# A change to a kernel

A Trainium2 kernel in raw Bass. Each change is traced through the code before it is run; then its result is given, and at the end why.

## The inputs

From the reference program:

~~~python
D_MODEL = 1024
BATCH = 1
SEQ = 512
DEPTH = 2
EPS = 1e-6
HEAD_DIM = 64
Q_BLOCK = 128
LRU_WIDTH = 512
LRU_BLOCKS = 8
LRU_BLOCK = LRU_WIDTH // LRU_BLOCKS
CONV_WIDTH = 4
LRU_C = 8.0
NSA_HEADS = 8
NSA_KV_GROUPS = 2
NSA_HPG = NSA_HEADS // NSA_KV_GROUPS
CMP_LEN = 32
CMP_STRIDE = 16
CMP_HIDDEN = 128
SLC_LEN = 64
SLC_TOPN = 8
WIN = 512
FORCE_SCORE = 1e4
DSA_HEADS = 16
DSA_KV_HEADS = 2
DSA_HPG = DSA_HEADS // DSA_KV_HEADS
IDX_HEADS = 8
IDX_DIM = 64
IDX_TOPK_MAX = 256
D_FF = -(-8 * D_MODEL // (3 * 256)) * 256
NSA_Q = NSA_HEADS * HEAD_DIM
NSA_KV = NSA_KV_GROUPS * HEAD_DIM
IN0_SIZES = (LRU_WIDTH, LRU_WIDTH, NSA_Q, NSA_KV, NSA_KV, NSA_KV, NSA_KV, NSA_KV, NSA_KV, NSA_HEADS * 3)
IN0 = sum(IN0_SIZES)
MIX0 = LRU_WIDTH + NSA_Q
IN1_SIZES = (DSA_HEADS * HEAD_DIM, DSA_KV_HEADS * HEAD_DIM, DSA_KV_HEADS * HEAD_DIM, IDX_HEADS * IDX_DIM, IDX_DIM, IDX_HEADS)
IN1 = sum(IN1_SIZES)
MIX1 = DSA_HEADS * HEAD_DIM
A_WIDTH = D_MODEL // 2
CHUNK = 128
BLOCK = 128
def setup_inputs(seed=0):
    out = dict(first_inputs(seed))
    for name, value in second_inputs(seed + 1).items():
        if name != "x":
            out[name + "_2"] = value
    return out
def setup_inputs(seed=0):
    import zlib
    import numpy as np
    out = dict(_drawn_inputs(seed))
    spreads = {}
    factors = {'l0_norm_mix': 3.32,
     'l0_norm_ffn': 2.95,
     'l0_mod_b': 2.993,
     'l0_conv_b': 4.936,
     'l0_lru_ba': 8.0,
     'l0_lru_bx': 8.0,
     'l0_cmp_pe_k': 7.447,
     'l0_cmp_w1_k': 2.783,
     'l0_cmp_w2_k': 2.684,
     'l1_norm_mix': 3.877,
     'l1_norm_ffn': 2.92,
     'l1_mod_b': 4.042,
     'even_norm_g_2': 3.423,
     'even_b_in_2': 3.221,
     'even_v_ln_g_2': 8.0,
     'even_v_ln_b_2': 8.0,
     'even_b_s_2': 6.364,
     'even_conv_b_2': 3.26,
     'even_conv_ln_g_2': 16.002,
     'even_conv_ln_b_2': 16.433,
     'odd_norm_g_2': 8.0,
     'ffn_norm_g_2': 3.054,
     'ffn_conv_b_2': 3.133,
     'final_norm_g_2': 8.092}
    for name, (base, spread) in spreads.items():
        noise = np.random.default_rng([zlib.crc32(name.encode()), seed]).standard_normal(out[name].shape)
        drawn = base * np.exp(spread * noise) if base else spread * noise
        out[name] = jnp.asarray(drawn.astype(out[name].dtype))
    for name, factor in factors.items():
        out[name] = (out[name] * factor).astype(out[name].dtype)
    return out
~~~

## The kernel

This version passes the check below. Parts that the changes do not touch are left out, as marked.

~~~python
from contextlib import ExitStack
import numpy as np
import concourse.bass as bass
from concourse import mybir
F32 = mybir.dt.float32
F32R = mybir.dt.float32r
ALU = mybir.AluOpType
ACT = mybir.ActivationFunctionType
AX_X = mybir.AxisListType.X
P = 128
D = 1024
T = 512
# ... lines 13 to 52 left out
TAPS_WITH = {P_TAP + _n: taps for _n, taps in enumerate((2, 2, 2, 2, 2, 4, 2, 4, 4, 2))}
POOL_TAPS = sum(TAPS_WITH.values())
# ... lines 55 to 88 left out
SCORES_AHEAD = 3
PICKED_BEFORE, PICKED_FIRST = 30, 32
COLS = {}
# ... lines 92 to 102 left out
def build(nc, A):
    with ExitStack() as ctx:
# ... lines 105 to 112 left out
        def sem(name):
            return ctx.enter_context(nc.semaphore(name))
        bank = [ctx.enter_context(nc.psum_tensor(f"bank{n}", [P, 512], F32)) for n in range(8)]
# ... lines 116 to 165 left out
        first_mods = [sb(f"first_mods{n}", [P, 4, KB * P], at=at)
                      for n, at in enumerate((hx + 16 * 1024, gx, gx + 16 * 1024, vx))]
# ... lines 168 to 180 left out
        probT = s("probT", [P, 4, T], 16)
# ... lines 182 to 251 left out
        rope_landed = sem("rope_landed")
        small_landed = sem("small_landed")
        filled = sem("filled")
        hi_ready = sem("hi_ready")
        lo_ready = sem("lo_ready")
        panel_done = sem("panel_done")
        bank_free = sem("bank_free")
        mod_summed = sem("mod_summed")
        mod_used = sem("mod_used")
        csil_ready = sem("csil_ready")
        squares_ready = sem("squares_ready")
        squares_added = sem("squares_added")
        acc_ready = sem("acc_ready")
        two_added = sem("two_added")
        sums_ready = sem("sums_ready")
        root_ready = sem("root_ready")
        inverse_ready = sem("inverse_ready")
        scaled_ready = sem("scaled_ready")
        seven_ready = sem("seven_ready")
        eight_ready = sem("eight_ready")
        rstd_ready = sem("rstd_ready")
        t_ready = sem("t_ready")
        h_hi_ready = sem("h_hi_ready")
        h_lo_ready = sem("h_lo_ready")
        yout_ready = sem("yout_ready")
        yout_stored = sem("yout_stored")
        silu_ready = sem("silu_ready")
        cgate_ready = sem("cgate_ready")
        prod_ready = sem("prod_ready")
        f_hi_ready = sem("f_hi_ready")
        f_lo_ready = sem("f_lo_ready")
        score_ready = sem("score_ready")
        masked_ready = sem("masked_ready")
        exp_ready = sem("exp_ready")
        pt_done = sem("pt_done")
        pt_even = sem("pt_even")
        pt_odd = sem("pt_odd")
        pv_done = sem("pv_done")
        factor_ready = sem("factor_ready")
        weights_ready = sem("weights_ready")
        ot_hi = sem("ot_hi")
        ot_lo = sem("ot_lo")
        spexp = sem("spexp")
        conv_ready = sem("conv_ready")
        lgate_done = sem("lgate_done")
        lsig_ready = sem("lsig_ready")
        ltanh_ready = sem("ltanh_ready")
        lsqrt_ready = sem("lsqrt_ready")
        ldecay_ready = sem("ldecay_ready")
        agelu_ready = sem("agelu_ready")
        y_ready = sem("y_ready")
        y_hi = sem("y_hi")
        y_lo = sem("y_lo")
        hid_done = sem("hid_done")
        blocks_ready = sem("blocks_ready")
        hid_ready = sem("hid_ready")
        cmp_done = sem("cmp_done")
        cmp_ready = sem("cmp_ready")
        gate_done = sem("gate_done")
        gate_split = sem("gate_split")
        gate_sig = sem("gate_sig")
        gate_turned = sem("gate_turned")
        hid_turned = sem("hid_turned")
        hid_copied = sem("hid_copied")
        cs_added = sem("cs_added")
        scanned = sem("scanned")
        cs_done = sem("cs_done")
        cmax_ready = sem("cmax_ready")
        cexp_ready = sem("cexp_ready")
        cpt_done = sem("cpt_done")
        cpt_copied = sem("cpt_copied")
        cscaled = sem("cscaled")
        idx_done = sem("idx_done")
        ki_ready = sem("ki_ready")
# ... lines 326 to 358 left out
        def taps_beside(p):
            start = 1 + sum(n for q, n in TAPS_WITH.items() if q < p)
# ... lines 361 to 374 left out
        ADD_AT = [SQ_AT[r] - KB * (r > 0) - sum(q < r for q in LAST_BY_PE) for r in range(12)]
# ... lines 376 to 409 left out
        UNITS = (UNITS0, UNITS1, UNITS2)
        N_UNIT = len(UNITS0)
        N_STEP = 4 * KB
        assert all(len(units) == N_UNIT and sum(map(len, units)) == N_STEP for units in UNITS)
        STEP_AT = [[sum(map(len, units[:n])) for n in range(N_UNIT + 1)] for units in UNITS]
        def steps_of(run, n):
            out, off = [], 0
            for step, (i, c, br) in enumerate(UNITS[run][n], STEP_AT[run][n]):
# ... lines 418 to 421 left out
        def masked_count(run, n, w, b):
            at, size = STEP_AT[run][n], len(UNITS[run][n])
            return 2 * (N_STEP * run + at) + b * size + w + 1
# ... lines 425 to 442 left out
        EARLY = (2, 1, 2)
# ... lines 444 to 452 left out
        ENDED = ({4 + 5 * c: (c,) for c in range(4)},
                 {},
                 {5 * m + n: (2 * m + w,) for m in range(KB // 2) for w, n in enumerate((2, 4))})
        for _c in range(0, KB, 2):
            ENDED[1][2 * _c + 2] = ((_c, 0), (_c, 2))
            ENDED[1][2 * _c + 3] = ((_c + 1, 0), (_c + 1, 2))
            ENDED[1][2 * KB + _c // 2] = ((_c, 1),)
        OT_AT = [sum(len(parts) for of in ENDED[:run] for parts in of.values()) for run in range(3)]
        BANK_FREE = ({5 * c: c - 1 for c in range(2, 4)}, {}, {})
        for _c in range(2, KB):
            BANK_FREE[1][2 * (_c // 2 * 2) + _c % 2] = 2 * (_c - 1)
            BANK_FREE[2][5 * (_c // 2) + 2 * (_c % 2)] = _c - 1
        for _m in range(KB // 2):
            BANK_FREE[1][2 * KB + _m] = 2 * KB - 2 + _m
        def ended(run, n):
            return ENDED[run].get(n, ()) if n >= 0 else ()
        def events_until(run, n):
            return OT_AT[run] + sum(len(parts) for at, parts in ENDED[run].items() if at <= n)
        def out_part_of(run, part, of):
            if run != 1:
                return of[:, FIRST_OUT[run] + part, :]
            c, i = part
            if i == 1:
                return of[:, c:c + 2, P:2 * P]
            return of[:, c, P * i:P * i + (2 * P if i == 2 else P)]
        def bank_part_of(run, part):
            if run != 1:
                return bank[4 + part % 2][:, :]
            c, i = part
            if i == 1:
                return out_bank(1, 1, c)[:, 0:2 * P].rearrange("p (c t) -> p c t", c=2)
            return out_bank(1, i, c)[:, P * i:P * i + (2 * P if i == 2 else P)]
        def row_of(n, b, off, w):
            return prob[:, PROB_SLOT[n % PROB_STEPS], b, off:off + w]
        def out_landed(run, k):
            c = k - FIRST_OUT[run]
            last = max(n for n in ENDED[run] if any(part == c or run == 1 and part in ((c, 1), (c - 1, 1)) and part[0] // 2 == c // 2
                                                    for part in ENDED[run][n]))
# ... lines 491 to 504 stand in the diff
                if after is not None:
                    sp_.wait_ge(lo_ready, after)
                sp_.dma_start(raw[:, p % RING if slot is None else slot, :], A["panels"][p])\
                    .then_inc(raw_landed[p % RING if slot is None else slot], 16)
            def load_block(w, b, after=None):
                if after is not None:
                    sp_.wait_ge(mod_summed, after)
                sp_.dma_start(modraw[:, w, :], A["blocks"][b]).then_inc(mod_landed[w], 16)
            def load_first(n):
                sp_.dma_start(first_mods[n][:, :, :], A["first"][n]).then_inc(first_landed[n], 16)
            sp_.dma_start(cols[:, :], A["cols"]).then_inc(consts_landed, 16)
            sp_.dma_start(x[:, :, :], A["x"]).then_inc(x_landed, 16)
            load_first(0)
            for p in range(3):
                load_raw(p)
            for n in range(1, BATCHES):
                load_first(n)
            load_raw(3)
            for p in range(MOD_UNTIL):
                load_raw(p + RING, after=p + 1)
                if p in PAIR_AT:
                    m = PAIR_AT[p]
                    for w in range(2):
                        load_block(w, 2 * m + w, block_freed(m, w) if m else None)
            p_first = MOD_UNTIL + RING
            n = (N_PANELS - p_first) // 4
            with sp_.Fori(0, n) as it:
                for j in range(4):
                    load_raw(it * 4 + (p_first + j), (p_first + j) % RING, it * 4 + (p_first + j - RING + 1))
            for p in range(p_first + 4 * n, N_PANELS):
                load_raw(p, after=p - RING + 1)
        @block.gpsimd
        def _(pool):
# ... lines 538 to 548 left out
            def weights(run, n):
                steps = steps_of(run, n)
                pool.wait_ge(factor_ready, N_UNIT * run + n + 1)
# ... lines 552 to 557 left out
            def attention(run):
                for n in range(EARLY[run], N_UNIT):
# ... lines 560 to 608 left out
        def _(pe):
# ... lines 610 to 703 left out
            def column_sums_twice():
                pe.wait_ge(acc_ready, 5)
                for w, of in enumerate((acc, acc2)):
# ... lines 707 to 710 left out
            def ffn(layer, p0, r):
                f, p = FC * layer, p0
                up, down = UP_FROM[layer], DOWN_FROM[layer]
                for n, size in enumerate(PARTS):
                    begun = 0
                    if n == 0 and r in FOLDED:
                        panel(p, p % RING, *up, moving=(h_lo_ready, KB * H_OF[r]))
                        column_sums(r)
                        panel(p + 1, (p + 1) % RING, *up)
                        spread(r, bank[5], QB)
                        begun = 2
                    elif n == 0:
                        by_k(p, *up, KB * H_OF[r], range(KB))
                        panel(p + 3, (p + 3) % RING, *up)
                        begun = 4
                    panels(p + begun, 2 * size - begun, *up)
                    p += 2 * size
                    if layer == 1 and n == len(PARTS) - 1:
                        panels(p, KB, *down, size, moving=(f_lo_ready, f))
                    else:
                        two_first(p, *down, size, f)
                        panels(p + 2, KB - 2, *down, size)
                    p += KB
                    f += size
            def attention(run, p_out, last_panels=None):
                at = N_UNIT * run
                def scores(n):
                    if run == 0 and n == 0:
                        pe.wait_ge(bank_free, P_VS)
                        pe.wait_ge(cpt_copied, 2)
                    if run == 1 and n == 0:
                        pe.wait_ge(bank_free, P_Q1 + 1)
                        pe.wait_ge(relu_ready, 2 * len(INDEX))
                    if run == 1 and n == 1:
                        pe.wait_ge(v1t_ready, 1)
                    if n == EVICTED_FOR[run]:
# ... lines 747 to 754 stand in the diff
                                          k_of(run, i, c, br, b), start=True, stop=True)
                            if w == len(UNITS[run][n]) - 1:
# ... lines 757 to 767 stand in the diff
                    if n in BANK_FREE[run]:
                        pe.wait_ge(ot_lo, events_until(run, BANK_FREE[run][n]) if run == 1 else OT_AT[run] + BANK_FREE[run][n])
                    if run == 0 and n % 5 == 0:
                        c = n // 5
                        for b in range(2):
                            pe.matmul(out_bank(0, 0, c)[rows_of(b), :].rearrange("p (i t) -> p i t", i=QB),
                                      vdiag[:, 2 * (c % 2) + b, :], cpT[:, c // 2, :, :], start=True, stop=False)
                    pe.wait_ge(pt_even, at + n + 1)
                    pe.wait_ge(pt_odd, at + n + 1)
                    for _, off, i, c, br in steps_of(run, n):
                        out, to = out_bank(run, i, c), out_column(run, i, c)
                        for j in range(i + 1):
                            for b in range(2):
                                m = pe.matmul(out[rows_of(b), to:to + P], v_of(run, c, br, b, j),
                                              probT[:, 2 * (n % 2) + b, off + P * j:off + P * j + P],
                                              start=(run > 0 and j == 0), stop=(j == i and (run > 0 or n % 5 == 4)))
                    m.then_inc(pv_done, 1)
                def out_part(p, ks):
                    slot, (m_hi, m_lo) = p % RING, OUT_IN[run]
                    if ks[0] == 0:
                        pe.wait_ge(lo_ready, p + 1)
                        pe.wait_ge(bank_free, p - RING + 1)
                    for k in ks:
                        if k >= FIRST_OUT[run]:
                            pe.wait_ge(ot_lo, out_landed(run, k))
                        m = three(bank[slot][:, :], w_hi[:, slot, P * k:P * k + P], w_lo[:, slot, P * k:P * k + P],
                                  m_hi[:, k, :], m_lo[:, k, :], k == 0, k == KB - 1)
                    if ks[-1] == KB - 1:
                        m.then_inc(panel_done, 1)
                if last_panels is not None:
# ... lines 798 to 809 stand in the diff
                for p in (p_out, p_out + 1):
                    out_part(p, range(KB - 1))
                for p in (p_out, p_out + 1):
                    out_part(p, range(KB - 1, KB))
            pe.wait_ge(csil_ready, 1)
            spread_crow()
            pe.wait_ge(filled, 1)
            for n in range(KB // 2):
                pe.wait_ge(two_added, n + 1)
                for j in range(QB):
                    m = pe.matmul(bank[j][:, 0:1], sq0[:, 2 * n, P * j:P * j + P], ones[:, 0:1],
                                  start=(n == 0), stop=(n == KB // 2 - 1))
            m.then_inc(sums_ready, 1)
            spread(0, bank[5], QB)
            by_k(0, h_hi, h_lo, 0, (0, 1))
            first_block(2)
            by_k(0, h_hi, h_lo, 0, (2, 3))
            first_block(3)
            by_k(0, h_hi, h_lo, 0, (4, 5, 6, 7))
            def lru_gates(c):
                pe.wait_ge(conv_ready, c + 1)
                pe.wait_ge(lru_landed, 16)
                for w in range(2):
                    for b in range(2):
                        m = pe.matmul(bank[4 + w][HD * b:HD * b + HD, :], lruw[HD * b:HD * b + HD, w, c, :],
                                      xc[HD * b:HD * b + HD, c, :], start=True, stop=True)
                m.then_inc(lgate_done, 1)
            def hidden(kv):
                pe.wait_ge(w1_landed, 32)
                pe.wait_ge(blocks_ready, kv + 1)
                for l in range(CMP_STRIDE):
                    m = pe.matmul(bank[4][64 * kv:64 * kv + 64, 0:P], blocks[:, kv, l, :], w1[:, kv, l, :],
                                  start=(l == 0), stop=(l == CMP_STRIDE - 1))
                m.then_inc(hid_done, 1)
# ... lines 844 to 876 left out
            for p in range(3, P_VS):
# ... lines 878 to 883 left out
                elif p == 5:
                    pe.wait_ge(lsig_ready, 2)
                    gate_products()
                elif p == 6:
                    pe.wait_ge(gate_sig, 1)
                    hidden(1)
                elif p == 7:
                    pe.wait_ge(hid_ready, 2)
                    lru_gates(1)
                elif p == 8:
                    pe.wait_ge(lsig_ready, 4)
                    hidden_and_gates_turned()
                elif p == 9:
                    pe.wait_ge(hid_copied, 1)
                    second_layer()
                elif p == 10:
# ... lines 900 to 902 left out
                elif p == 11:
                    pe.wait_ge(cs_added, 1)
                    lru_gates(2)
                elif p == 12:
                    pe.wait_ge(lsig_ready, 6)
                    lru_gates(3)
                elif p == 14:
# ... lines 910 to 923 left out
            def index_scores(m):
# ... lines 925 to 927 left out
                elif m >= 2:
# ... lines 929 to 1063 left out
            for p in range(P_Q3, P_V3):
# ... lines 1065 to 1067 left out
                elif p == P_Q3 + 1:
# ... lines 1069 to 1080 left out
        def _(act):
            def split_hi(p, slot=None, landed=None):
# ... lines 1083 to 1089 left out
                act.activation(w_hi[:, slot, :], raw[:, slot, :], ACT.Copy).then_inc(hi_ready, 1)
# ... lines 1091 to 1108 left out
            def first_high():
                for k in range(KB):
# ... lines 1111 to 1123 left out
                    elif k >= 2:
# ... lines 1125 to 1134 left out
            def project_folded(p0, r):
                for n in range(KB):
                    act.wait_ge(bank_free, p0 + n + 1)
                    act.activation(FOLD_IN[r][0][:, n, :], x[:, n, :], ACT.Copy, scale=gain(r, n)).then_inc(h_hi_ready, 1)
# ... lines 1139 to 1144 left out
            def ffn(layer, p0, r):
                f, p = FC * layer, p0
                for part, size in enumerate(PARTS):
                    with act.Fori(0, size // 2) as it:
                        for a in range(2):
                            slot = (p + 2 * a) % RING
                            if layer < 2:
                                act.wait_ge(panel_done, it * 4 + (p + 2 * a + 1))
                                act.activation(silu[:, a, :], bank[slot][:, :], ACT.Silu).then_inc(silu_ready, 1)
                                split_hi_loop(it, p + 2 * a + RING)
                            else:
                                split_hi_loop(it, p + 2 * a + RING)
                                act.wait_ge(cgate_ready, it * 2 + (f + a + 1 - 2 * FC))
                                act.activation(silu[:, a, :], cgate[:, a, :], ACT.Silu).then_inc(silu_ready, 1)
                            act.wait_ge(prod_ready, it * 2 + (f + a + 1))
                            act.activation(DOWN_FROM[layer][0][:, it * 2 + a, :], prod[:, a, :], ACT.Copy).then_inc(f_hi_ready, 1)
                            split_hi_loop(it, p + 2 * a + 1 + RING)
                    p += 2 * size
                    f += size
                    if part < len(PARTS) - 1:
                        with act.Fori(0, KB // 4) as it:
                            for j in range(4):
                                split_hi_loop(it, p + j + RING)
                    elif layer in (0, 3):
                        project(p, r + 1)
                    else:
                        project_folded(p, 5 if layer == 1 else 8)
                    p += KB
            def exponentials(run, n):
                for b in range(2):
                    for w, (step, off, i, _, _) in enumerate(steps_of(run, n)):
                        u, row = stat_at(run, step, b), row_of(n, b, off, P * (i + 1))
                        act.wait_ge(masked_ready, masked_count(run, n, w, b))
                        act.activation(row, row, ACT.Exp, bias=stat[:, 0, u:u + 1], scale=-1.0,
                                       accum_out=stat[:, 1, u:u + 1]).then_inc(exp_ready, 1)
            def attention(run):
                at = N_UNIT * run
                def copy_even(n):
# ... lines 1183 to 1192 stand in the diff
                    act.activation(h_hi[:, of, :], ya[:, of, :], ACT.Copy).then_inc(y_hi, 1)
                def out_high(n):
                    for part in ended(run, n):
# ... lines 1196 to 1214 stand in the diff
            act.activation(csil[:, :], cols[:, COLS["c"]:COLS["c"] + KB], ACT.Silu).then_inc(csil_ready, 1)
            act.wait_ge(filled, 2)
            act.activation(sp[:, 1, :], sp[:, 0, :], ACT.Exp, scale=-1.0).then_inc(spexp, 1)
            act.wait_ge(x_landed, 16)
            for n in range(KB):
                act.activation(sq0[:, n, :], x[:, n, :], ACT.Square).then_inc(squares_ready, 1)
            act.activation(root[:, 6 * QB - 1:6 * QB], one, ACT.Sqrt)
            for p in range(3):
                split_hi(p)
            act.wait_ge(sums_ready, 1)
            for j in range(QB):
                m = act.activation(root[:, j:j + 1], bank[j][:, 0:1], ACT.Sqrt, bias=EPS, scale=1.0 / D)
            m.then_inc(root_ready, 1)
            first_high()
            act.wait_ge(h_lo_ready, KB)
            act.dma_start(lruw[:, :, :, :], A["lruw"]).then_inc(lru_landed, 16)
            act.dma_start(peT[:, :, :], A["pe"]).then_inc(pe_landed, 16)
            act.dma_start(w2[:, :, :], A["w2"]).then_inc(w1_landed, 16)
            act.dma_start(w1[:, :, :, :], A["w1"]).then_inc(w1_landed, 16)
            act.dma_start(w_small[:, :, 0:24], A["w_gates"]).then_inc(small_landed, 16)
            act.dma_start(cmask[:, :, :], A["cmask"]).then_inc(cmask_landed, 16)
            def copy_out(p):
                act.wait_ge(panel_done, p + 1)
                if p == P_Q0:
                    act.wait_ge(bank_free, P_Q0)
                if p < P_AGATE:
                    out = q0[:, p - P_Q0, :]
                elif p < P_KS:
                    out = ya[:, p - P_AGATE, :]
                else:
                    out = (ksT if p == P_KS else kwT)[:, :]
                act.activation(out, bank[p % RING][:, :], ACT.Copy).then_inc(bank_free, 1)
            def hidden_gelu(kv):
# ... lines 1248 to 1266 left out
            for p in range(P_OUT0):
                if p == 2:
                    act.wait_ge(small_landed, 16)
                    act.activation(wg_hi[:, :, :], w_small[:, :, :], ACT.Copy).then_inc(gate_split, 1)
                elif p == 3:
                    for half in range(2):
                        m = act.activation(crow[:, T * half:T * half + T], CROW[half][:, :], ACT.Copy)
                    m.then_inc(crow_ready, 1)
                elif p == 4:
                    hidden_gelu(0)
                elif p == 5:
                    lru_sigmoids(0)
                elif p == 6:
                    act.wait_ge(gate_done, 1)
                    act.activation(gT[0:24, :], bank[5][0:24, :], ACT.Sigmoid).then_inc(gate_sig, 1)
                elif p == 7:
                    hidden_gelu(1)
                    act.dma_start(mask[:, :, :], A["causal"]).then_inc(masks_landed, 16)
                elif p == 8:
                    lru_sigmoids(1)
                elif p == 9:
                    lru_decays((0, 1))
                elif p == 12:
# ... lines 1290 to 1292 left out
                elif p == 13:
                    lru_sigmoids(3)
                elif p == 14:
                    lru_decays((2, 3))
                elif p == 15:
                    act.wait_ge(cpt_done, 1)
                    for half in range(2):
                        act.activation(cpT[:, half, :, :], bank[4 + half][:, :].rearrange("p (i t) -> p i t", i=QB), ACT.Copy)\
# ... lines 1301 to 1306 left out
                if p == P_VS:
                    exponentials(0, 0)
                    exponentials(0, 1)
# ... lines 1310 to 1322 left out
            act.activation(wiT[HD:P, :], bank[P_KI % RING][HD:P, :], ACT.Copy).then_inc(ki_ready, 1)
            split_hi(P_KI + RING)
            split_hi(P_V1 + RING)
            def index_relu(n):
# ... lines 1327 to 1331 left out
                elif n >= 4:
                    act.wait_ge(idx_pool_added, n - IDX_HEADS - 3)
                act.activation(row, bank[4 + n % 4][:, 0:P * (i + 1)], ACT.Relu, scale=IDX_SCALE).then_inc(relu_ready, 1)
                if n >= IDX_HEADS:
                    act.drain()
                    act.activation(row, row, ACT.Copy, scale=small[:, i, hh:hh + 1]).then_inc(idx_scaled, 1)
# ... lines 1338 to 1340 left out
            for p in range(P_Q1, P_OUT1):
                if p == P_OUT1 - 1:
                    exponentials(1, 0)
# ... lines 1344 to 1346 left out
                act.activation(q1[:, p - P_Q1, :], bank[p % RING][:, :], ACT.Copy).then_inc(bank_free, 1)
                if p < P_OUT1 - 1:
                    split_hi(p + RING)
                if p == P_OUT1 - 2:
                    act.wait_ge(v1_turned, 1)
                    act.activation(v1t[:, :, :], bank[6][:, :].rearrange("p (j n) -> p j n", j=QB), ACT.Copy)\
# ... lines 1353 to 1369 left out
            act.activation(rb4[:, :], bank[5][:, :], ACT.Copy).then_inc(rb4_ready, 1)
            def make_taps(p):
                for k in taps_beside(p):
# ... lines 1373 to 1376 left out
                    act.activation(tapped[:, k % 2, :], pad[:, 1, k:k + T], ACT.Copy, scale=col("cconv", 4 * k + 1))\
                        .then_inc(tap_made, 1)
            for c in range(4):
# ... lines 1380 to 1389 left out
                if c == 1:
                    for k in range(PE_TAPS):
                        m = act.activation(diag(k), ident[:, :], ACT.Copy, scale=col("cconv", 4 * k + 3))
# ... lines 1393 to 1402 left out
            act.activation(cout[:, 3, :], bank[PE_TAP_BANK][:, :], ACT.Copy).then_inc(chunk3_ready, 1)
# ... lines 1404 to 1410 left out
            for c in range(4):
                act.wait_ge(y_ready, LC + c + 1)
                act.activation(h_hi[:, c, :], ysp[:, c % 2, :], ACT.Copy).then_inc(y_hi, 1)
# ... lines 1414 to 1429 left out
            for p in range(P_Q3, P_V3):
# ... lines 1431 to 1436 left out
                for half in range(4):
                    of = half ^ 1
                    m = act.activation(rot[32 * half:32 * half + 32, n % 2, :], bank[p % RING][32 * of:32 * of + 32, :],
                                       ACT.Copy)
# ... lines 1441 to 1444 left out
            for p in range(P_V3, P_OUT3):
                if p == P_OUT3 - 2:
                    exponentials(2, 0)
                    exponentials(2, 1)
# ... lines 1449 to 1460 left out
        def _(dve):
# ... lines 1462 to 1591 left out
            def ffn(layer, p0, r):
# ... lines 1593 to 1598 left out
                for part, size in enumerate(PARTS):
# ... lines 1600 to 1629 left out
                    if part < len(PARTS) - 1:
                        for n in range(KB):
                            sum_mods(p + n)
                            add_x(p + n, n, out_gate(layer, True, n))
                    elif layer in (0, 3):
                        project(layer, p, r + 1, True)
                    else:
                        project_folded(layer, p, 5 if layer == 1 else 8, True)
                    p += KB
            def masked(run, n, b):
                dve.wait_ge(score_ready, 2 * (N_UNIT * run + n) + b + 1)
                if n >= PROB_STEPS:
                    dve.wait_ge(pt_done, 2 * (N_UNIT * run + n - PROB_STEPS) + 2)
                for step, off, i, _, _ in steps_of(run, n):
                    w, u = P * (i + 1), stat_at(run, step, b)
                    dve.tensor_tensor_reduce(row_of(n, b, off, w), score_bank(run, n, b)[:, off:off + w], mask[:, i, 0:w],
                                             -SCALE, HIGHEST, ADD, ALU.min, stat[:, 0, u:u + 1])\
                        .then_inc(masked_ready, 1)
            def invert(run, n):
                steps = steps_of(run, n)
                u = stat_at(run, steps[0][0], 0)
                dve.wait_ge(exp_ready, masked_count(run, n, len(steps) - 1, 1))
                m = dve.reciprocal(stat[:, 2, u:u + 2 * len(steps)], stat[:, 1, u:u + 2 * len(steps)])
                if run == 0:
                    dve.drain()
                    for step, _, i, c, br in steps:
                        u = stat_at(run, step, 0)
                        gate = small[:, i, :].rearrange("p (b c n) -> p c n b", b=2, n=3)[:, c, br, :]
                        m = dve.tensor_tensor(stat[:, 2, u:u + 2], stat[:, 2, u:u + 2], gate, MUL)
                m.then_inc(factor_ready, 1)
            def attention(run, beside=None, times=0):
                at = N_UNIT * run
                until = 2 * KB - 1
                def copy_odd(n):
# ... lines 1664 to 1670 stand in the diff
                        dve.wait_ge(ot_hi, events_until(run, n))
# ... lines 1672 to 1699 stand in the diff
                own = COLS[("g0mix", "g0ffn", "g1mix", "g1ffn")[r]]
                dve.scalar_tensor_tensor(out=gains[:, KB * r:KB * r + KB], in0=modv[:, at:at + KB], scalar=1.0,
                                         in1=cols[:, own:own + KB], op0=ADD, op1=MUL)
                dve.drain()
            def sum_rows(n, ws):
                dve.wait_ge(first_landed[n], 16)
                for w in ws:
                    for half in range(2):
                        row = first_mods[n][:, w, T * half:T * half + T]
                        m = dve.scalar_tensor_tensor(out=row, in0=row, scalar=1.0, in1=CROW[half][:, :],
                                                     op0=MUL, op1=MUL, accum_out=modhalf[:, half, w:w + 1])
                if ws[-1] == 3:
                    m.then_inc(mod_summed, 1)
            def sum_pair(m, landed):
                for w in range(2):
                    dve.wait_ge(mod_landed[w], landed)
                    dve.scalar_tensor_tensor(out=modraw[:, w, :], in0=modraw[:, w, :], scalar=1.0, in1=crow[:, :],
                                             op0=MUL, op1=MUL, accum_out=modacc[:, w:w + 1]).then_inc(mod_summed, 1)
                dve.drain()
                at = COLS["modb"] + MOD_FIRST
                to, bias = (of.rearrange("p (n w) -> p n w", w=2)[:, m, :]
                            for of in (modv[:, MOD_FIRST:2 * MOD], cols[:, at:at + 2 * MOD - MOD_FIRST]))
                dve.tensor_tensor(to, modacc[:, :], bias, ADD)
                dve.drain()
            def sum_mods(p):
                if p in PAIR_AT:
                    m = PAIR_AT[p]
                    sum_pair(m, 16 * (m + 1))
            dve.memset(ones[:, :], 1.0)
            dve.memset(plain[:, 0:1], 1.0)
            dve.memset(plain[:, 1:2], 0.0)
            dve.drain()
            dve.sem_inc(filled, 1)
            lam = cols[:, COLS["lam"]:COLS["lam"] + LC]
# ... lines 1734 to 1765 left out
            def first_mod(n):
                dve.drain()
                biased, own = COLS["modb"], COLS["g0mix"]
                for w, at in enumerate((2 * n, 2 * n + 1, KB + 2 * n, KB + 2 * n + 1)):
# ... lines 1770 to 1776 left out
                for k in (2 * n, 2 * n + 1):
                    m = dve.tensor_scalar(gains[:, k:k + 1], modv[:, KB + k:KB + k + 1], 1.0, cols[:, own + k:own + k + 1], ADD, MUL)
# ... lines 1779 to 1898 left out
            for p in range(P_OUT0):
# ... lines 1900 to 1905 left out
                elif p == 2:
                    dve.wait_ge(gate_split, 1)
                    dve.tensor_tensor(wg_lo[:, :, :], w_small[:, :, :], wg_hi[:, :, :].bitcast(F32), SUB).then_inc(gate_split, 1)
                elif p == 9:
                    turned_copies()
                elif p == 10:
                    diagonals()
                elif p == 11:
                    compressed_max()
                elif p == 13:
# ... lines 1916 to 1922 left out
                elif p == P_VW:
                    invert(0, 0)
                    masked(0, 1, 0)
                    masked(0, 1, 1)
                    recurrence_gated(0)
                    invert(0, 1)
# ... lines 1929 to 1934 left out
                elif p == 10:
                    lru_scan(0)
                elif p == 12:
                    lru_scan(1)
                elif p == 14:
                    lru_scan(2)
                elif p == 15:
                    lru_scan(3)
                elif p == 16:
                    dve.wait_ge(masks_landed, 16)
                    masked(0, 0, 0)
                    masked(0, 0, 1)
# ... lines 1947 to 1999 left out
            for b in range(2):
                masked(1, 0, b)
# ... lines 2002 to 2004 left out
            invert(1, 0)
# ... lines 2006 to 2181 left out
            for p in range(P_V3 + 2, P_OUT3, 2):
                if p == P_OUT3 - 2:
                    for n in range(EARLY[2]):
                        for b in range(2):
                            masked(2, n, b)
                    invert(2, 0)
                    invert(2, 1)
# ... lines 2189 to 2206 left out
    g, u, out, at = panel_arrays(wg), panel_arrays(wu), [], 0
# ... lines 2208 to 2212 left out
def laid_out(a):
# ... lines 2214 to 2243 left out
    batches = [np.stack([by_row[b] if n < 2 or w else mods[b] for w, b in enumerate(of)]) for n, of in enumerate(first_of)]
# ... lines 2245 to 2273 left out
    for b in range(2):
        for w_, name in enumerate(("l0_lru_wa", "l0_lru_wx")):
# ... lines 2276 to 2312 left out
~~~

## The check

Each version is built for the chip and then run in the instruction-level simulator with its race detector on. The run must end, and the outputs must be finite and agree with the reference within bounds. A version can fail by a data race, a semaphore race, a deadlock, NaN or inf, wrong values, a read of memory that it has not written, or a refusal by the build. The simulator fills memory that was never written with NaN and refuses most reads of bytes that still belong to an earlier tile.

## Change 1, to the kernel above

~~~diff
--- before.py
+++ after.py
@@ -491,14 +491,19 @@
             return events_until(run, last)
         def odd_by_scalar(run, n):
             return run == 0 and n % 4 == 0 or run == 1 and n < N_UNIT // 2
-        SCORE_BANKS = ((6, 7, 0, 1),) * 3
+        BANK_PAIRS = ((6, 7), (0, 1), (2, 3))
         EVICTED_FOR = (3, 2, 3)
         SPLIT_BESIDE = ({10: P_OUT0 + 2, 13: P_OUT0 + 3}, {12: P_OUT1 + 3}, {10: P_OUT3 + 2, 13: P_OUT3 + 3})
         PROB_SLOT = (0, 2, 3, 1)
         def score_bank(run, n, b):
-            own = SCORE_BANKS[run]
-            fixed = max(EARLY[run], 1)
-            return bank[4 + b] if n < fixed else bank[own[(2 * (n - fixed) + b) % len(own)]]
+            if n < EARLY[run]:
+                return bank[4 + b]
+            turn_of_use = n - 2 if n <= 4 else 2 * n - 5 - (n + 1) % 2
+            return bank[BANK_PAIRS[(turn_of_use + 2 - EARLY[run]) % 3][b]]
+        def turn_bank(run, n, b):
+            return bank[BANK_PAIRS[(2 * n + 3 - n % 2 + 2 - EARLY[run]) % 3][b]]
+        def masked_until(run, n):
+            return 2 * (N_STEP * run + STEP_AT[run][n + 1])
         @block.sync
         def _(sp_):
             def load_raw(p, slot=None, after=None):
@@ -747,8 +752,13 @@
                         pe.wait_ge(bank_free, p_out)
                     if 0 < n < EARLY[run]:
                         pe.wait_ge(masked_ready, masked_count(run, n, 0, 0) - 1)
-                    elif n > max(EARLY[run], 1):
-                        pe.wait_ge(masked_ready, masked_count(run, n - 1, 0, 0) - 1)
+                    elif n == 4:
+                        pe.wait_ge(masked_ready, masked_until(run, 1))
+                    elif n > 4 and n % 2:
+                        pe.wait_ge(masked_ready, masked_until(run, n - 1))
+                    elif n > 4:
+                        pe.wait_ge(pt_even, at + n - 5)
+                        pe.wait_ge(pt_odd, at + n - 5)
                     for w, (_, off, i, c, br) in enumerate(steps_of(run, n)):
                         for b in range(2):
                             m = pe.matmul(score_bank(run, n, b)[:, off:off + P * (i + 1)], q_of(run, i, c, b),
@@ -757,11 +767,13 @@
                                 m.then_inc(score_ready, 1)
                 def turn(n):
                     pe.wait_ge(weights_ready, at + n + 1)
+                    if n == 0 or n % 2 and n + 2 < N_UNIT:
+                        pe.wait_ge(masked_ready, masked_until(run, n + 2))
                     for b, copied in enumerate((pt_even, pt_odd)):
-                        if n:
+                        if n and n % 2 == 0:
                             pe.wait_ge(copied, at + n)
                         for j in range(QB):
-                            m = pe.transpose(bank[2 + b][:, P * j:P * j + P],
+                            m = pe.transpose(turn_bank(run, n, b)[:, P * j:P * j + P],
                                              prob[:, PROB_SLOT[n % PROB_STEPS], b, P * j:P * j + P], ident[:, :])
                         m.then_inc(pt_done, 1)
                 def values(n):
@@ -798,12 +810,16 @@
                     last_panels(lambda j: scores(j // 2) if j in range(0, 2 * EARLY[run], 2) else None)
                 for n in range(EARLY[run], SCORES_AHEAD):
                     scores(n)
-                for n in range(N_UNIT):
-                    if n + SCORES_AHEAD < N_UNIT:
-                        scores(n + SCORES_AHEAD)
+                for n in range(0, N_UNIT, 2):
+                    for ahead in (n + SCORES_AHEAD, n + SCORES_AHEAD + 1):
+                        if ahead < N_UNIT:
+                            scores(ahead)
                     turn(n)
+                    turn(n + 1)
                     if n:
+                        values(n - 2)
                         values(n - 1)
+                values(N_UNIT - 2)
                 values(N_UNIT - 1)
                 if run == 0:
                     pe.wait_ge(y_lo, LC)
@@ -1183,10 +1199,10 @@
                     act.wait_ge(pt_done, 2 * (at + n) + 1)
                     if n >= 2:
                         act.wait_ge(pv_done, at + n - 1)
-                    act.activation(probT[:, 2 * (n % 2), :], bank[2][:, :], ACT.Copy).then_inc(pt_even, 1)
+                    act.activation(probT[:, 2 * (n % 2), :], turn_bank(run, n, 0)[:, :], ACT.Copy).then_inc(pt_even, 1)
                     if odd_by_scalar(run, n):
                         act.wait_ge(pt_done, 2 * (at + n) + 2)
-                        act.activation(probT[:, 2 * (n % 2) + 1, :], bank[3][:, :], ACT.Copy).then_inc(pt_odd, 1)
+                        act.activation(probT[:, 2 * (n % 2) + 1, :], turn_bank(run, n, 1)[:, :], ACT.Copy).then_inc(pt_odd, 1)
                 def recurrence_high(c):
                     act.wait_ge(y_ready, c + 1)
                     of = (2, 3, 0, 1)[c]
@@ -1196,19 +1212,23 @@
                         act.wait_ge(pv_done, at + n + 1)
                         act.activation(out_part_of(run, part, OUT_IN[run][0]), bank_part_of(run, part), ACT.Copy)\
                             .then_inc(ot_hi, 1)
-                for n in range(N_UNIT):
-                    if n >= SCORES_AHEAD:
-                        copy_even(n - SCORES_AHEAD)
-                    if n >= EARLY[run]:
-                        exponentials(run, n)
+                def unit(n):
+                    exponentials(run, n)
                     if n in SPLIT_BESIDE[run]:
                         split_hi(SPLIT_BESIDE[run][n])
                     if run == 0 and n in (4, 5, 6, 7):
                         recurrence_high(n - 4)
-                    out_high(n - SCORES_AHEAD - 1)
-                for n in range(N_UNIT - SCORES_AHEAD, N_UNIT):
+                for n in range(EARLY[run], SCORES_AHEAD):
+                    unit(n)
+                for n in range(0, N_UNIT, 2):
+                    for ahead in (n + SCORES_AHEAD, n + SCORES_AHEAD + 1):
+                        if ahead < N_UNIT:
+                            unit(ahead)
                     copy_even(n)
+                    copy_even(n + 1)
+                    out_high(n - 2)
                     out_high(n - 1)
+                out_high(N_UNIT - 2)
                 out_high(N_UNIT - 1)
             act.dma_start(ident[:, :], A["ident"]).then_inc(consts_landed, 16)
             act.wait_ge(consts_landed, 32)
@@ -1664,7 +1684,7 @@
                     dve.wait_ge(pt_done, 2 * (at + n) + 2)
                     if n >= 2:
                         dve.wait_ge(pv_done, at + n - 1)
-                    dve.tensor_copy(probT[:, 2 * (n % 2) + 1, :], bank[3][:, :]).then_inc(pt_odd, 1)
+                    dve.tensor_copy(probT[:, 2 * (n % 2) + 1, :], turn_bank(run, n, 1)[:, :]).then_inc(pt_odd, 1)
                 def out_low(n):
                     to_hi, to_lo = OUT_IN[run]
                     if ended(run, n):
@@ -1672,28 +1692,33 @@
                     for part in ended(run, n):
                         dve.tensor_tensor(out_part_of(run, part, to_lo), bank_part_of(run, part),
                                           out_part_of(run, part, to_hi).bitcast(F32), SUB).then_inc(ot_lo, 1)
-                early = EARLY[run]
-                for n in range(N_UNIT):
-                    if n >= early:
-                        masked(run, n, 0)
-                    if n >= SCORES_AHEAD and not odd_by_scalar(run, n - SCORES_AHEAD):
-                        copy_odd(n - SCORES_AHEAD)
-                    if n >= early:
-                        masked(run, n, 1)
-                    if n > early:
-                        invert(run, n - 1)
-                    out_low(n - SCORES_AHEAD - 2)
+                def unit(n):
+                    for b in range(2):
+                        masked(run, n, b)
                     if run == 1 and n < until:
                         more = max(n - 1, 0) * times // (until - 2) - max(n - 2, 0) * times // (until - 2)
                         for _ in range(more):
                             beside()
-                invert(run, N_UNIT - 1)
-                for n in range(N_UNIT - SCORES_AHEAD, N_UNIT):
-                    if not odd_by_scalar(run, n):
-                        copy_odd(n)
-                    out_low(n - 2)
-                out_low(N_UNIT - 2)
-                out_low(N_UNIT - 1)
+                for n in range(EARLY[run], SCORES_AHEAD):
+                    unit(n)
+                    if n > EARLY[run]:
+                        invert(run, n - 1)
+                for n in range(0, N_UNIT, 2):
+                    if n + 2 < N_UNIT:
+                        invert(run, n + 2)
+                    if n + 3 < N_UNIT:
+                        unit(n + 3)
+                    out_low(n - 4)
+                    out_low(n - 3)
+                    if n + 4 < N_UNIT:
+                        unit(n + 4)
+                    if n + 3 < N_UNIT:
+                        invert(run, n + 3)
+                    for turned in (n, n + 1):
+                        if not odd_by_scalar(run, turned):
+                            copy_odd(turned)
+                for n in range(N_UNIT - 4, N_UNIT):
+                    out_low(n)
                 dve.drain()
             def set_gains(r):
                 at = (r // 2) * MOD + (1 if r % 2 == 0 else 4) * KB
~~~

### Trace

1. Hunks in order.
 - `score_bank`, `turn_bank`, `masked_until`: scores and transposes now rotate over PSUM pairs (6,7), (0,1), (2,3). The fixed transpose banks 2 and 3 go.
 - PE `scores`: new waits on `masked_ready` or `pt_even`/`pt_odd`.
 - PE `turn`: a `masked_ready` wait is added for n = 0 and for odd n with n + 2 < N_UNIT. The `copied` wait remains only for even n > 0.
 - PE loop: two units per trip, with `values` two at a time.
 - ACT `copy_even`: reads `turn_bank`, including the odd half when `odd_by_scalar`.
 - ACT loop: `unit(n+3)`, `unit(n+4)`, two copies, two `out_high`.
 - DVE `copy_odd`: reads `turn_bank(run, n, 1)`.
 - DVE loop: regrouped by two, with `out_low` four and three behind.

2. Bank rotation, by use number.
 - `turn_of_use` gives s2=0, s3=1, s4=2, s5=5, s6=6, s7=9, s8=10. `turn_bank` gives t0=3, t1=4, t2=7, t3=8, t4=11, t5=12.
 - The numbers never repeat. With EARLY 2 the pair is use%3: s2 and t0 on (6,7), s3 and t1 on (0,1), s4 and s5 on (2,3), s6 on (6,7) after t0.
 - In run 1 everything shifts by one. s1 has use -1 and lands on (6,7), behind `pe.wait_ge(v1t_ready, 1)` as before. s2 is on (0,1) with the `EVICTED_FOR` wait.

3. Does each use wait for the use three earlier?
 - s4 in run 1 follows s1: `masked_until(run, 1)`. s5 follows s4: `masked_until(run, 4)`. s7 follows s6: `masked_until(run, 6)`.
 - t0 follows s2 and t1 follows s3: `masked_until(run, n + 2)`. t3 follows s5 by the same line.
 - t2 follows t1: `pe.wait_ge(copied, at + n)` with at+2.
 - s6 follows t0: `pt_even` and `pt_odd` at at+1. s8 follows t2: at+3.
 - End, N_UNIT = 20: t17 (use 36) follows s19 (33), n+2 = 19. t18 (39) follows t17 by at+18. t19 (40) shares its pair with t14 (31), already covered by t16's wait for at+16. `STEP_AT[20]` exists.
 As counts, every distance is met.

4. Is there a cycle of waits?
 - Trip 0: DVE does `invert(2)`, `unit(3)`, then `unit(4)`, whose `masked` waits for t0. PE issues s3, s4 and t0 with `masked_until(2)`, already reached in the prelude.
 - Trip 2: s5 needs masks to 4, s6 needs copies of t0, t2 needs copies of t1, and t3 needs `masked_until(5)`, given by DVE `unit(5)`. `unit(6)` needs t2. `copy_odd(2)` needs `pv_done` at+1 from `values(0)`, issued after t3.
 - Run 1, last: `values(16)` needs `out_low(14)` and `values(17)` needs `out_low(15)`, both in DVE trip 18 before its copies. `values(18)` and `values(19)` need `out_low(16)` and `out_low(17)`, after `out_high(16)` and `out_high(17)` in ACT trip 18.
 - Run 2: `values(7)` needs two events, the second from `out_low(4)` in DVE trip 8. `values(7)` is in PE trip 8.
 No cycle is found among the printed lines. The pool loop and the `y_ready` producers are left out.

5. The prob slots: `masked` for n ≥ 4 still waits `pt_done` of n-4. `probT` has two halves, and copies for n ≥ 2 wait `pv_done` at+n-1, the values of n-2. Both stand unchanged.

6. Who increments `pt_odd`? `odd_by_scalar` is `run == 0 and n % 4 == 0 or run == 1 and n < N_UNIT // 2`. In run 0 ACT does the odd copies of units 0, 4, 8, 12 and 16, and DVE does all the others. Two engines therefore raise one semaphore, and a count names a particular copy only if their increments are ordered.

7. What ordered them before? The removed form was `if n:` in front of `pe.wait_ge(copied, at + n)`. The transpose of unit n+1 into its odd bank waited for the odd copy of unit n, so DVE's copy of unit 1, behind `pt_done`, came after ACT's copy of unit 0.

8. What orders them now? For n = 1 the test `n and n % 2 == 0` is false, so t1 goes out with only `weights_ready` at+2 and `masked_until(0, 3)`.
 - DVE trip 0: `invert(2)`, `unit(3)`, `unit(4)`, `invert(3)`, then `copy_odd(1)`. It waits `pt_done` at 2*1+2 = 4, and no `pv_done` wait applies since n < 2.
 - ACT trip 0: `unit(3)`, `unit(4)` with `recurrence_high(0)`, `copy_even(0)`, the odd copy of unit 0 incrementing `pt_odd`, then `copy_even(1)`.
 - DVE waits for ACT's exponentials of units 2 and 3 only. Nothing makes it wait for ACT's odd copy of unit 0, nor ACT for DVE's copy of unit 1. ACT must even pass exp(4) and `recurrence_high(0)` first, so DVE can readily be earlier.

9. Which wait is exposed? In PE trip 2, `scores(6)` waits `pt_even` ≥ 1 and `pt_odd` ≥ 1. `pt_even` 1 comes from ACT's even copy of unit 0, which precedes the odd copy on that queue. `pt_odd` 1 may be DVE's unit 1. The wait can pass with ACT still to read bank 7 (t0 odd), while s6 writes bank 7. No later DVE or ACT line in front of `scores(6)` closes this. `turn(2)` waits for 2, which needs both copies, but it comes after `scores(6)`. The same shape recurs for units 4 and 5 at `scores(10)`, which waits `pt_odd` ≥ 5.

10. Is the other direction or another run also exposed? In run 1 the split at n = 10 falls between trips, and t10 waits for count at+10, all ACT increments. Run 2 is all DVE. `pt_even` is all ACT. Only run 0 mixes engines inside a trip.

11. Weighing. Banks, counts and loop ends hold, and no deadlock is found. The fault is `pt_odd` in run 0: increments by ACT (unit 0) and DVE (unit 1) are unordered while PE waits for ≥ 1, a value either can supply. The unordered pair exists on every schedule. The resulting overwrite of bank 7 is a possible data race behind the same wait. The forecast is a semaphore race, reported first.

Verdict before the run: it fails with a semaphore race (chance of passing: 6 in 100).

### Result

The version failed with a semaphore race.

~~~text
SemaphoreRace: PE (I-1791) waits for semaphore $161 pt_odd >= 1, which can be met by Activation (I-10922) (incremented it to 1) and also by DVE (I-14025) (incremented it to 2): on hardware the wait may pass after either.
~~~

## Trying a fix

Steps 8 and 9 found this: in `scores(6)`, `pt_odd >= 1` can be met by Activation I-10922 (unit 0, to 1) or DVE I-14025 (unit 1, to 2). Each pair needs one copying engine; `n % 8 < 2` supplies it, covers the pair of units 4 and 5, and needs no new wait.

~~~diff
--- before.py
+++ after.py
@@ -491,5 +491,5 @@
             return events_until(run, last)
         def odd_by_scalar(run, n):
-            return run == 0 and n % 4 == 0 or run == 1 and n < N_UNIT // 2
+            return run == 0 and n % 8 < 2 or run == 1 and n < N_UNIT // 2
         BANK_PAIRS = ((6, 7), (0, 1), (2, 3))
         EVICTED_FOR = (3, 2, 3)
~~~

Both odd copies of a pair now share one queue, and engines change only where an even `turn` waits for `pt_odd` at `at + n` before raising `pt_done`. So count 1 means unit 0 was copied. ACT adds units 1, 9 and 17 and drops 4 and 12; its even copies already need the same turns, so no cycle appears. The main risk is a second fault in the left-out pool or `beside` lines under the regrouped loops. Chance of passing: 80 in 100.

The patched version passed the check.

The run confirms that the semaphore race is gone and no other fault shows; it was not run on a chip. The patch cures the fault. "engines change only where an even `turn` waits" is false: from run 0 to run 1 the order comes from `values(19)`. "Each pair needs one copying engine" is too strong: if `scores(6)` waited for `pt_odd` at `at + 2`, it would count both copies, and `scores(10)` could wait for `at + 6` in the same way. Putting the copy wait back in every odd `turn` would not do: `turn(3)` would wait for the copies of unit 2, these wait in `pv_done` for `values(0)`, and PE issues `values(0)` only after `turn(3)`, which is a deadlock. Given up: ACT and DVE sharing the copies of units 1, 9 and 17.

## Why change 1 failed

An increment that a wait does not count is safe if it is ordered after the wait or after the increments that the wait counted. DVE's increment for unit 1 was ordered neither after the wait for `pt_odd >= 1` nor after ACT's increment for unit 0, so either could satisfy that wait, as the message says. Before the change, `if n:` in front of `pe.wait_ge(copied, at + n)` held each odd transpose until the previous unit's odd copy. A chip could be harmed: `scores(6)` could write bank 7 while ACT still reads it. The Trainium skill's PSUM page says that such an overlap raises `PSUM_COLLISION` and mostly gives the reader wrong data.

The trace in hindsight. The forecast before the first run was right. Steps 8 and 9 decided it. Step 10 is false in "t10 waits for count at+10, all ACT increments". In run 1 `at` is 20, so the count is 30, with 15 DVE and 5 ACT increments from run 0; only the last ten are all ACT's. Its conclusion stands, since `values(19)` of run 0 first waits for 20. The result confirms the unordered pair. It does not show the bank 7 overwrite or the recurrence at `scores(10)`; in the patched version one engine makes both odd copies of each pair, which removes both. Step 4's freedom from deadlock rested partly on the left-out pool loop, and the patched version, whose run ended, supports it.

To carry over. When a change batches two units and drops a wait between them, check every semaphore that different engines raise for those units: the dropped wait may have been what ordered their increments.
